# GpSimd ordering between the S5 block-diagonal fill and the clearing of the convolution shift buffers in the even mixer's input projection

A Trainium2 kernel in raw Bass, reviewed for correctness before it was run.

## The reference

~~~python
import math
import jax, jax.numpy as jnp
from jax import lax
import numpy as np
D_MODEL = 1024
BATCH = 1
SEQ = 512
DEPTH = 2
N_EVEN = (DEPTH + 1) // 2
N_ODD = DEPTH // 2
ALPHA = (2.0 * DEPTH) ** 0.25
BETA = (8.0 * DEPTH) ** -0.25
LN_EPS = 1e-5
NEG_INF = -1e30
D_S5 = D_MODEL // 2
S5_GROUP = 16
S5_GROUPS = D_S5 // S5_GROUP
S5_STATE = 64
DT_MIN = 0.001
DT_MAX = 0.1
D_CONV = D_MODEL // 2
CONV_WIDTH = 31
EVEN_IN = D_S5 + 2 * D_CONV
HEAD_DIM = 64
N_HEADS = D_MODEL // HEAD_DIM
N_KV_HEADS = 4
GQA = N_HEADS // N_KV_HEADS
CMP_LEN = 32
CMP_STRIDE = 16
SEL_LEN = 64
N_SELECT = 16
WINDOW = 512
Q_BLOCK = 64
FORCE_BONUS = 1e4
ROPE_THETA = 10000.0
Q_WIDTH = N_HEADS * HEAD_DIM
KV_WIDTH = N_KV_HEADS * HEAD_DIM
GATE_WIDTH = 3 * N_HEADS
ODD_IN = Q_WIDTH + 6 * KV_WIDTH + GATE_WIDTH
N_EXPERTS = 64
TOP_K = 8
D_EXPERT = D_MODEL // 4
D_SHARED = D_MODEL // 4
ROUTE_SCALE = 2.5
EXPERT_BLOCK = 128
kernel_name = "s5_conformer_nsa_moe_hybrid"
def layer_norm(x, g, b):
    xf = x.astype(jnp.float32)
    mu = xf.mean(-1, keepdims=True)
    var = jnp.square(xf - mu).mean(-1, keepdims=True)
    return ((xf - mu) * lax.rsqrt(var + LN_EPS) * g + b).astype(x.dtype)
def rope(t, pos):
    half = HEAD_DIM // 2
    inv = ROPE_THETA ** (-jnp.arange(half, dtype=jnp.float32) / half)
    ang = pos.astype(jnp.float32)[:, None] * inv[None, :]
    cos, sin = jnp.cos(ang)[None, :, None, :], jnp.sin(ang)[None, :, None, :]
    t1, t2 = t[..., :half], t[..., half:]
    return jnp.concatenate([t1 * cos - t2 * sin, t1 * sin + t2 * cos], axis=-1).astype(t.dtype)
def masked_softmax(s, mask):
    p = jax.nn.softmax(jnp.where(mask, s.astype(jnp.float32), NEG_INF), axis=-1)
    return jnp.where(mask, p, 0.0)
def _complex_affine_combine(e1, e2):
    a1r, a1i, b1r, b1i = e1
    a2r, a2i, b2r, b2i = e2
    return (a2r * a1r - a2i * a1i,
            a2r * a1i + a2i * a1r,
            a2r * b1r - a2i * b1i + b2r,
            a2r * b1i + a2i * b1r + b2i)
def s5_branch(u, lam_re, lam_im, log_dt, b_re, b_im, c_re, c_im, d_skip, w_glu, b_glu):
    f32 = jnp.float32
    bsz, seq, _ = u.shape
    u = u.astype(f32).reshape(bsz, seq, S5_GROUPS, S5_GROUP)
    lam_re, lam_im = lam_re.astype(f32), lam_im.astype(f32)
    dt = jnp.exp(log_dt.astype(f32))[:, None]
    decay = jnp.exp(lam_re * dt)
    a_re, a_im = decay * jnp.cos(lam_im * dt), decay * jnp.sin(lam_im * dt)
    den = lam_re ** 2 + lam_im ** 2
    f_re = ((a_re - 1.0) * lam_re + a_im * lam_im) / den
    f_im = (a_im * lam_re - (a_re - 1.0) * lam_im) / den
    b_re, b_im = b_re.astype(f32), b_im.astype(f32)
    bb_re = f_re[..., None] * b_re - f_im[..., None] * b_im
    bb_im = f_re[..., None] * b_im + f_im[..., None] * b_re
    bu_re = jnp.einsum('blgh,gph->blgp', u, bb_re)
    bu_im = jnp.einsum('blgh,gph->blgp', u, bb_im)
    shp = bu_re.shape
    _, _, x_re, x_im = lax.associative_scan(
        _complex_affine_combine,
        (jnp.broadcast_to(a_re, shp), jnp.broadcast_to(a_im, shp), bu_re, bu_im), axis=1)
    y = (jnp.einsum('blgp,ghp->blgh', x_re, c_re.astype(f32))
         - jnp.einsum('blgp,ghp->blgh', x_im, c_im.astype(f32))
         + d_skip.astype(f32) * u)
    y = jax.nn.gelu(y.reshape(bsz, seq, D_S5))
    return y * jax.nn.sigmoid(y @ w_glu.astype(f32) + b_glu.astype(f32))
def conv_branch(v, cv_w, cv_b, ln_g, ln_b):
    val, gate = jnp.split(v, 2, axis=-1)
    h = val * jax.nn.sigmoid(gate)
    h = lax.conv_general_dilated(h, cv_w[:, None, :].astype(h.dtype), (1,), [(CONV_WIDTH - 1, 0)],
                                 dimension_numbers=('NWC', 'WIO', 'NWC'),
                                 feature_group_count=D_CONV) + cv_b
    return jax.nn.silu(layer_norm(h, ln_g, ln_b))
def even_mixer(x, w_in, b_in, lam_re, lam_im, log_dt, b_re, b_im, c_re, c_im, d_skip,
               w_glu, b_glu, cv_w, cv_b, cv_ln_g, cv_ln_b, w_out):
    h = x @ w_in + b_in
    y_a = s5_branch(h[..., :D_S5], lam_re, lam_im, log_dt, b_re, b_im, c_re, c_im,
                    d_skip, w_glu, b_glu).astype(x.dtype)
    y_b = conv_branch(h[..., D_S5:], cv_w, cv_b, cv_ln_g, cv_ln_b)
    return jnp.concatenate([y_a, y_b], axis=-1) @ w_out
def compress(t, w, pe):
    seq = t.shape[1]
    n_cmp = (seq - CMP_LEN) // CMP_STRIDE + 1
    idx = np.arange(n_cmp)[:, None] * CMP_STRIDE + np.arange(CMP_LEN)[None, :]
    tb = t[:, idx]
    return jnp.einsum('bnlhd,lde->bnhe', tb + pe[:, None, :], w)
def nsa_mixer(x, w_in, cmp_w_k, cmp_w_v, cmp_pe_k, cmp_pe_v, w_out):
    bsz, seq, _ = x.shape
    n_q = seq // Q_BLOCK
    n_cmp = (seq - CMP_LEN) // CMP_STRIDE + 1
    n_sb = seq // SEL_LEN
    n_sel = min(N_SELECT, n_sb)
    pos = jnp.arange(seq)
    sizes = [Q_WIDTH] + [KV_WIDTH] * 6 + [GATE_WIDTH]
    q, kc, vc, ks, vs, kw, vw, gl = jnp.split(x @ w_in, np.cumsum(sizes)[:-1].tolist(), axis=-1)
    kv = lambda t: t.reshape(bsz, seq, N_KV_HEADS, HEAD_DIM)
    q = rope(q.reshape(bsz, seq, N_HEADS, HEAD_DIM), pos) * (HEAD_DIM ** -0.5)
    kc, ks, kw = rope(kv(kc), pos), rope(kv(ks), pos), rope(kv(kw), pos)
    vc, vs, vw = kv(vc), kv(vs), kv(vw)
    gates = jax.nn.sigmoid(gl.astype(jnp.float32)).astype(x.dtype)
    k_cmp = compress(kc, cmp_w_k, cmp_pe_k)
    v_cmp = compress(vc, cmp_w_v, cmp_pe_v)
    cmp_end = jnp.arange(n_cmp) * CMP_STRIDE + CMP_LEN - 1
    c_start = np.arange(n_cmp) * CMP_STRIDE
    s_start = np.arange(n_sb) * SEL_LEN
    overlap = jnp.asarray(((c_start[:, None] < s_start[None, :] + SEL_LEN)
                           & (c_start[:, None] + CMP_LEN > s_start[None, :])).astype(np.float32))
    k_sb = ks.reshape(bsz, n_sb, SEL_LEN, N_KV_HEADS, HEAD_DIM).transpose(0, 3, 1, 2, 4)
    v_sb = vs.reshape(bsz, n_sb, SEL_LEN, N_KV_HEADS, HEAD_DIM).transpose(0, 3, 1, 2, 4)
    k_wp = jnp.pad(kw, ((0, 0), (WINDOW, 0), (0, 0), (0, 0)))
    v_wp = jnp.pad(vw, ((0, 0), (WINDOW, 0), (0, 0), (0, 0)))
    b_idx = jnp.arange(bsz)[:, None, None, None]
    h_idx = jnp.arange(N_KV_HEADS)[None, :, None, None]
    blk = jnp.arange(n_sb)
    sel_off = jnp.arange(SEL_LEN)
    win_off = jnp.arange(WINDOW + Q_BLOCK)
    def query_block(args):
        qb, gb, q0 = args
        t = q0 + jnp.arange(Q_BLOCK)
        p_c = masked_softmax(jnp.einsum('bqhgd,bnhd->bhgqn', qb, k_cmp),
                             cmp_end[None, :] <= t[:, None])
        o_c = jnp.einsum('bhgqn,bnhd->bqhgd', p_c.astype(qb.dtype), v_cmp)
        imp = jnp.einsum('bhgqn,ns->bhqs', p_c, overlap)
        cur = t // SEL_LEN
        allowed = blk[None, :] <= cur[:, None]
        forced = (blk[None, :] == 0) | (blk[None, :] == cur[:, None]) | (blk[None, :] == cur[:, None] - 1)
        score = jnp.where(allowed, imp + FORCE_BONUS * forced, -1.0)
        top, idx = lax.top_k(score, n_sel)
        k_sel = k_sb[b_idx, h_idx, idx].reshape(bsz, N_KV_HEADS, Q_BLOCK, n_sel * SEL_LEN, HEAD_DIM)
        v_sel = v_sb[b_idx, h_idx, idx].reshape(bsz, N_KV_HEADS, Q_BLOCK, n_sel * SEL_LEN, HEAD_DIM)
        kpos = (idx[..., None] * SEL_LEN + sel_off).reshape(bsz, N_KV_HEADS, Q_BLOCK, n_sel * SEL_LEN)
        m_s = jnp.repeat(top >= 0, SEL_LEN, axis=-1) & (kpos <= t[:, None])
        p_s = masked_softmax(jnp.einsum('bqhgd,bhqkd->bhgqk', qb, k_sel), m_s[:, :, None])
        o_s = jnp.einsum('bhgqk,bhqkd->bqhgd', p_s.astype(qb.dtype), v_sel)
        k_w = lax.dynamic_slice_in_dim(k_wp, q0, WINDOW + Q_BLOCK, axis=1)
        v_w = lax.dynamic_slice_in_dim(v_wp, q0, WINDOW + Q_BLOCK, axis=1)
        wpos = q0 - WINDOW + win_off
        dist = t[:, None] - wpos[None, :]
        m_w = (wpos[None, :] >= 0) & (dist >= 0) & (dist < WINDOW)
        p_w = masked_softmax(jnp.einsum('bqhgd,bkhd->bhgqk', qb, k_w), m_w)
        o_w = jnp.einsum('bhgqk,bkhd->bqhgd', p_w.astype(qb.dtype), v_w)
        return gb[..., 0:1] * o_c + gb[..., 1:2] * o_s + gb[..., 2:3] * o_w
    q_blocks = q.reshape(bsz, n_q, Q_BLOCK, N_KV_HEADS, GQA, HEAD_DIM).swapaxes(0, 1)
    g_blocks = gates.reshape(bsz, n_q, Q_BLOCK, N_KV_HEADS, GQA, 3).swapaxes(0, 1)
    starts = jnp.arange(n_q, dtype=jnp.int32) * Q_BLOCK
    o = lax.map(query_block, (q_blocks, g_blocks, starts))
    return o.swapaxes(0, 1).reshape(bsz, seq, Q_WIDTH) @ w_out
def moe(x, router_w, router_b, w_gate, w_up, w_down, s_gate, s_up, s_down):
    bsz, seq, d = x.shape
    n = bsz * seq
    xt = x.reshape(n, d)
    scores = jax.nn.sigmoid(xt.astype(jnp.float32) @ router_w.astype(jnp.float32))
    _, idx = lax.top_k(scores + router_b.astype(jnp.float32), TOP_K)
    gate = jnp.take_along_axis(scores, idx, axis=1)
    gate = gate / gate.sum(-1, keepdims=True) * ROUTE_SCALE
    n_assign = n * TOP_K
    flat_e = idx.reshape(-1)
    flat_tok = jnp.arange(n_assign, dtype=jnp.int32) // TOP_K
    order = jnp.argsort(flat_e)
    e_sorted = flat_e[order]
    counts = jnp.bincount(flat_e, length=N_EXPERTS)
    padded = (counts + EXPERT_BLOCK - 1) // EXPERT_BLOCK * EXPERT_BLOCK
    pad_end = jnp.cumsum(padded)
    pad_start = pad_end - padded
    start = jnp.cumsum(counts) - counts
    dest = pad_start[e_sorted] + jnp.arange(n_assign) - start[e_sorted]
    n_rows = -(-n_assign // EXPERT_BLOCK) * EXPERT_BLOCK + N_EXPERTS * EXPERT_BLOCK
    n_blk = n_rows // EXPERT_BLOCK
    row_tok = jnp.full((n_rows,), n, jnp.int32).at[dest].set(flat_tok[order])
    row_gate = jnp.zeros((n_rows,), jnp.float32).at[dest].set(gate.reshape(-1)[order]).astype(x.dtype)
    blk_exp = jnp.minimum(jnp.searchsorted(pad_end, jnp.arange(n_blk) * EXPERT_BLOCK, side='right'),
                          N_EXPERTS - 1)
    x_pad = jnp.concatenate([xt, jnp.zeros((1, d), xt.dtype)], axis=0)
    def expert_rows(args):
        tok, g, e = args
        xb = x_pad[tok]
        h = jax.nn.silu(xb @ w_gate[e]) * (xb @ w_up[e])
        return (h @ w_down[e]) * g[:, None]
    y_rows = lax.map(expert_rows, (row_tok.reshape(n_blk, EXPERT_BLOCK),
                                   row_gate.reshape(n_blk, EXPERT_BLOCK), blk_exp))
    routed = jnp.zeros((n + 1, d), x.dtype).at[row_tok].add(y_rows.reshape(n_rows, d))[:n]
    shared = (jax.nn.silu(xt @ s_gate) * (xt @ s_up)) @ s_down
    return (routed + shared).reshape(bsz, seq, d)
def setup_inputs(seed: int = 0) -> dict:
    key = jax.random.key(seed)
    keys = iter(jax.random.split(key, 48))
    f32 = jnp.float32
    nrm = lambda shape, scale: jax.random.normal(next(keys), shape, f32) * scale
    NE, NO, G, P, HC = N_EVEN, N_ODD, S5_GROUPS, S5_STATE, S5_GROUP
    d_mix = D_S5 + D_CONV
    return {
        "x": nrm((BATCH, SEQ, D_MODEL), 1.0),
        "ev_w_in": nrm((NE, D_MODEL, EVEN_IN), D_MODEL ** -0.5),
        "ev_b_in": nrm((NE, EVEN_IN), 0.02),
        "s5_lam_re": -0.5 + nrm((NE, G, P), 0.01),
        "s5_lam_im": math.pi * jnp.arange(P, dtype=f32) + nrm((NE, G, P), 0.01),
        "s5_log_dt": jax.random.uniform(next(keys), (NE, G), f32, math.log(DT_MIN), math.log(DT_MAX)),
        "s5_b_re": nrm((NE, G, P, HC), (2.0 * HC) ** -0.5),
        "s5_b_im": nrm((NE, G, P, HC), (2.0 * HC) ** -0.5),
        "s5_c_re": nrm((NE, G, HC, P), P ** -0.5),
        "s5_c_im": nrm((NE, G, HC, P), P ** -0.5),
        "s5_d": nrm((NE, G, HC), 1.0),
        "s5_w_glu": nrm((NE, D_S5, D_S5), D_S5 ** -0.5),
        "s5_b_glu": nrm((NE, D_S5), 0.02),
        "cv_w": nrm((NE, CONV_WIDTH, D_CONV), CONV_WIDTH ** -0.5),
        "cv_b": nrm((NE, D_CONV), 0.02),
        "cv_ln_g": 1.0 + nrm((NE, D_CONV), 0.02),
        "cv_ln_b": nrm((NE, D_CONV), 0.02),
        "ev_w_out": nrm((NE, d_mix, D_MODEL), d_mix ** -0.5 * BETA),
        "od_w_in": nrm((NO, D_MODEL, ODD_IN), D_MODEL ** -0.5),
        "cmp_w_k": nrm((NO, CMP_LEN, HEAD_DIM, HEAD_DIM), (CMP_LEN * HEAD_DIM) ** -0.5),
        "cmp_w_v": nrm((NO, CMP_LEN, HEAD_DIM, HEAD_DIM), (CMP_LEN * HEAD_DIM) ** -0.5),
        "cmp_pe_k": nrm((NO, CMP_LEN, HEAD_DIM), 0.1),
        "cmp_pe_v": nrm((NO, CMP_LEN, HEAD_DIM), 0.1),
        "od_w_out": nrm((NO, Q_WIDTH, D_MODEL), Q_WIDTH ** -0.5 * BETA),
        "ln1_g": 1.0 + nrm((DEPTH, D_MODEL), 0.02),
        "ln1_b": nrm((DEPTH, D_MODEL), 0.02),
        "ln2_g": 1.0 + nrm((DEPTH, D_MODEL), 0.02),
        "ln2_b": nrm((DEPTH, D_MODEL), 0.02),
        "router_w": nrm((DEPTH, D_MODEL, N_EXPERTS), D_MODEL ** -0.5),
        "router_b": nrm((DEPTH, N_EXPERTS), 0.01),
        "ex_w_gate": nrm((DEPTH, N_EXPERTS, D_MODEL, D_EXPERT), D_MODEL ** -0.5),
        "ex_w_up": nrm((DEPTH, N_EXPERTS, D_MODEL, D_EXPERT), D_MODEL ** -0.5),
        "ex_w_down": nrm((DEPTH, N_EXPERTS, D_EXPERT, D_MODEL), D_EXPERT ** -0.5 * BETA),
        "sh_w_gate": nrm((DEPTH, D_MODEL, D_SHARED), D_MODEL ** -0.5),
        "sh_w_up": nrm((DEPTH, D_MODEL, D_SHARED), D_MODEL ** -0.5),
        "sh_w_down": nrm((DEPTH, D_SHARED, D_MODEL), D_SHARED ** -0.5 * BETA),
    }
def reference(x, ev_w_in, ev_b_in, s5_lam_re, s5_lam_im, s5_log_dt, s5_b_re, s5_b_im, s5_c_re,
              s5_c_im, s5_d, s5_w_glu, s5_b_glu, cv_w, cv_b, cv_ln_g, cv_ln_b, ev_w_out,
              od_w_in, cmp_w_k, cmp_w_v, cmp_pe_k, cmp_pe_v, od_w_out,
              ln1_g, ln1_b, ln2_g, ln2_b, router_w, router_b, ex_w_gate, ex_w_up, ex_w_down,
              sh_w_gate, sh_w_up, sh_w_down):
    h = x
    for layer in range(DEPTH):
        i = layer // 2
        if layer % 2 == 0:
            mix = even_mixer(h, ev_w_in[i], ev_b_in[i], s5_lam_re[i], s5_lam_im[i], s5_log_dt[i],
                             s5_b_re[i], s5_b_im[i], s5_c_re[i], s5_c_im[i], s5_d[i],
                             s5_w_glu[i], s5_b_glu[i], cv_w[i], cv_b[i], cv_ln_g[i], cv_ln_b[i],
                             ev_w_out[i])
        else:
            mix = nsa_mixer(h, od_w_in[i], cmp_w_k[i], cmp_w_v[i], cmp_pe_k[i], cmp_pe_v[i],
                            od_w_out[i])
        h = layer_norm(ALPHA * h + mix, ln1_g[layer], ln1_b[layer])
        ffn = moe(h, router_w[layer], router_b[layer], ex_w_gate[layer], ex_w_up[layer],
                  ex_w_down[layer], sh_w_gate[layer], sh_w_up[layer], sh_w_down[layer])
        h = layer_norm(ALPHA * h + ffn, ln2_g[layer], ln2_b[layer])
    return h
_drawn_inputs = setup_inputs
def setup_inputs(seed=0):
    import zlib
    import numpy as np
    out = dict(_drawn_inputs(seed))
    spreads = {}
    factors = {'ev_b_in': 3.154,
     's5_lam_re': 200.0,
     's5_b_glu': 8.0,
     'cv_ln_g': 3.087,
     'cv_ln_b': 3.298,
     'cmp_pe_k': 200.0,
     's5_lam_im': 29.152,
     's5_log_dt': 30.576,
     's5_b_re': 31.976,
     's5_b_im': 31.312,
     's5_c_re': 28.112,
     's5_c_im': 37.472}
    for name, (base, spread) in spreads.items():
        noise = np.random.default_rng([zlib.crc32(name.encode()), seed]).standard_normal(out[name].shape)
        drawn = base * np.exp(spread * noise) if base else spread * noise
        out[name] = __import__('jax').numpy.asarray(drawn.astype(out[name].dtype))
    for name, factor in factors.items():
        out[name] = (out[name] * factor).astype(out[name].dtype)
    return out
~~~

## The kernel before

This version failed with a data race:

~~~text
RaceCondition: Serialization hazard (Pool instruction with Q7 core 0 writing SBUF partitions 64-79 then Pool instruction with Q7 core 4 writing SBUF partitions 64-79): the earlier instruction is Pool instruction #13 and engine Pool is only synchronized with Pool instructions through #9 when the current instruction issues; two Q7 cores both reading, or both writing, the same 16 SBUF partitions at the same time can corrupt data and hang the Pool engine (seen on trn2 hardware). Make the Pool engine wait for the earlier instruction's completion before it issues the current one.
Earlier instruction:
I-133 :  PL TensorCopy out=[dt.float32@even_bdiag_set+65584:[[1024, 64], [64, 16], [1, 16]]] in=[dt.float32@even_b_set+33024:[[512, 64], [1, 256]]]  update:S[evin_bdiag_ready]++1
Current instruction:
I-135 :  PL Memset wait:S[evin_product_done]>=4 out=[dt.float32@wide_set:[[8192, 128], [540, 4], [1, 30]]] mode=Const constant=0  update:S[evin_cleared]++1
~~~

Parts that the change does not touch are left out, as marked.

~~~python
from contextlib import ExitStack
import numpy as np
from concourse import mybir
from concourse.bass import IndirectOffsetOnAxis, ds
BF16 = mybir.dt.bfloat16
F32, F32R, U32, I32 = mybir.dt.float32, mybir.dt.float32r, mybir.dt.uint32, mybir.dt.int32
ALU, ACT, AX = mybir.AluOpType, mybir.ActivationFunctionType, mybir.AxisListType
class Names:
    pass
P = 128
SEQ, D, NT = 512, 1024, 4
KC = D // P
E, TOPK, DE = 64, 8, 256
HC = DE // P
ALPHA, EPS, ROUTE_SCALE = 4.0 ** 0.25, 1e-5, 2.5
HP = P // 2
STEPS, SLOTS = 3, 4
MIN_ROUNDS, MAX_ROUNDS = SEQ * TOPK // P // SLOTS, 32
NBT = 1 + SLOTS * (MAX_ROUNDS - 1) + 2
NBP = NBT + 2
FIRST = 0
NLIST = 10
TABLES = 5
class Part:
# ... lines 25 to 34 left out
    def sb(self, name, shape, dtype=F32):
        return self.stack.enter_context(self.nc.sbuf_tensor(f"{self.name}_{name}", shape, dtype))
    def ps(self, name, shape, dtype=F32):
        return self.stack.enter_context(self.nc.psum_tensor(f"{self.name}_{name}", shape, dtype))
    def sem(self, name):
        self.sems.append(self.nc.alloc_semaphore(f"{self.name}_{name}"))
# ... lines 41 to 58 left out
def moe_layer(nc, g, w, layer, out=None):
    with Part(nc, f"moe{layer}") as s:
# ... lines 61 to 121 left out
        ON_DVE, EARLY = (4, 4, 4, 5), 3
# ... lines 123 to 874 left out
HD, NH, NKV, WIN_ROWS = 64, 16, 4, 31
NCMP, CSTRIDE, CLEN = (SEQ - 32) // 16 + 1, 16, 32
def constant_table():
# ... lines 878 to 883 left out
    parts = {
        "ident": np.eye(P), "upto": p[:, None] <= p[None, :], "ones": np.ones((P, P)), "negones": -np.ones((P, P)),
        "rowno": np.repeat(p[:, None], P, 1), "slotno": np.repeat(p[None, :] + 1, P, 0),
        "thresholds": np.where((p == FIRST)[:, None], np.tile(np.concatenate([[-1.0], np.arange(1, 4) * P]), 2)[None, :],
# ... lines 888 to 890 left out
        "tokhi": np.arange(NT)[None, :] * P + p[:, None] // 16 * 16, "toklo": np.repeat(p[:, None] % 16, NT, 1),
        "rowhi": (np.arange(NT)[None, :] * P + p[:, None] // 16 * 16) * TOPK, "rowlo": np.repeat(p[:, None] % 16, NT, 1) * TOPK - 1,
        "negtrash": -(SEQ * TOPK + p[:, None]),
        "cos": np.cos(ang), "sin": np.sin(ang) * np.where(p[:, None] % HD < HD // 2, 1.0, -1.0),
        "causal": np.concatenate([np.zeros((P, (NT - 1) * P)), np.where(p[None, :] > p[:, None], 1e30, 0.0)], axis=1),
        "cmpmask": np.where(ends[None, None, :] > t, 1e30, 0.0).reshape(P, -1),
        "anycmp": (p[:, None] >= CLEN - 1),
    }
    table = np.concatenate([np.asarray(v, np.float32) for v in parts.values()], axis=1)
    at, where = 0, {}
    for k, v in parts.items():
        where[k] = (at, at + v.shape[1])
        at += v.shape[1]
    return np.ascontiguousarray(table), where
def load_constants(nc, g, const_dram, where):
    cs = nc.alloc_sbuf_tensor("const_sb", [P, const_dram.shape[1]], F32)
    g.c = {k: cs[:, a:b] for k, (a, b) in where.items()}
    g.const_sb = cs
def make_wide(nc, g):
    g.wide = nc.alloc_sbuf_tensor("wide", [P, KC, D], F32)
    g.wide_landed = nc.alloc_semaphore("wide_landed")
    loads = []
    def load_wide(sp, source):
        loads.append(source)
        sp.dma_start(g.wide[:], source).then_inc(g.wide_landed, 16)
    def wait_wide(pe):
        pe.wait_ge(g.wide_landed, 16 * len(loads))
    def wide_value():
        return 16 * len(loads)
    g.load_wide, g.wait_wide, g.wide_value = load_wide, wait_wide, wide_value
class Norm:
    def __init__(self, s, g, tag, gamma, beta, scale, shift):
        self.g, self.gamma, self.beta = g, scale, shift
        self.gamma_dram, self.beta_dram = gamma, beta
        self.stats, self.mv = s.sb(f"{tag}_stats", [P, NT, 2, 6]), s.sb(f"{tag}_mv", [P, NT, 2])
        self.std, self.rstd, self.eps = s.sb(f"{tag}_std", [P, NT]), s.sb(f"{tag}_rstd", [P, NT]), s.sb(f"{tag}_eps", [P, 1])
        self.loaded, self.eps_ready = s.sem(f"{tag}_loaded"), s.sem(f"{tag}_eps_ready")
        self.mv_ready, self.std_ready, self.rstd_ready = s.sem(f"{tag}_mv_ready"), s.sem(f"{tag}_std_ready"), s.sem(f"{tag}_rstd_ready")
        self.centred, self.done = s.sem(f"{tag}_centred"), s.sem(f"{tag}_done")
        self.steps = Chain(s.sem(f"{tag}_dve_steps"))
    def load(self, sp):
        sp.dma_start(self.gamma[:], self.gamma_dram.partition_broadcast(P)).then_inc(self.loaded, 16)
        sp.dma_start(self.beta[:], self.beta_dram.partition_broadcast(P)).then_inc(self.loaded, 16)
    def wait_tile(self, engine, i):
        engine.wait_ge(self.done, i + 1)
    def dve_begin(self, dve):
        dve.memset(self.eps[:], EPS).then_inc(self.eps_ready, 1)
        dve.wait_ge(self.loaded, 32)
    def dve_tile(self, dve, i):
        for h in range(2):
            last = self.steps.mark(dve.bn_stats(self.stats[:, i, h, :], self.g.x[:, i, h * 512:(h + 1) * 512]))
        dve.wait_ge(self.steps.sem, last)
        dve.bn_aggr(self.mv[:, i, :], self.stats[:, i, :, :]).then_inc(self.mv_ready, 1)
        dve.wait_ge(self.mv_ready, i + 1)
        dve.scalar_tensor_tensor(self.g.x[:, i, :], self.g.x[:, i, :], self.mv[:, i, 0:1], self.gamma[:],
                                 ALU.subtract, ALU.mult).then_inc(self.centred, 1)
        dve.wait_ge(self.std_ready, i + 1)
        dve.reciprocal(self.rstd[:, i:i + 1], self.std[:, i:i + 1]).then_inc(self.rstd_ready, 1)
        dve.wait_ge(self.centred, i + 1)
        dve.wait_ge(self.rstd_ready, i + 1)
        dve.scalar_tensor_tensor(self.g.x[:, i, :], self.g.x[:, i, :], self.rstd[:, i:i + 1], self.beta[:],
                                 ALU.mult, ALU.add).then_inc(self.done, 1)
    def act_tile(self, act, i):
        act.wait_ge(self.eps_ready, 1)
        act.wait_ge(self.mv_ready, i + 1)
        act.activation(self.std[:, i:i + 1], self.mv[:, i, 1:2], ACT.Sqrt, bias=self.eps[:, 0:1]).then_inc(self.std_ready, 1)
DS5, G, GS, NS = 512, 32, 16, 64
TAPS, CT, PLAIN = 31, 4, 1
PAIRED = CT - PLAIN
NJ = G * NS // P
LC = P // GS
NCH = SEQ // LC
QP, NQ = P // 4, (TAPS + 1) // 4
HQ = SEQ + 4 * (NQ - 1)
QJ = NJ // 4
ROUND = 1.5 * 2.0 ** 23
TURN_HI, TURN_LO = 6.28125, 6.283185307179586 - 6.28125
TWO_PI = 6.283185
COLS = {}
for _name, _n in (("b_in", 12), ("b_glu", 4), ("cv_b", 4), ("ln_g", 4), ("ln_b", 4), ("taps", PAIRED * 4 * NQ), ("plain_taps", PLAIN * TAPS),
                  ("lam_re", NJ), ("lam_im", NJ), ("log_dt", NJ), ("skip", CT), ("power", LC + 1), ("chunk_time", NCH),
                  ("ident4", QP)):
    COLS[_name] = (sum(b - a for a, b in COLS.values()), sum(b - a for a, b in COLS.values()) + _n)
NCOLS = COLS["ident4"][1]
def even_layout(w):
    col = lambda v: np.ascontiguousarray(v.reshape(-1, P).T)
    state = lambda v: v.reshape(NJ, P).T
    across = lambda v: np.repeat(np.asarray(v, np.float32)[None, :], P, 0)
    taps = np.concatenate([w["cv_w"][0], np.zeros((1, DS5), np.float32)]).reshape(NQ, 4, CT, 4, QP)
    parts = [col(w["ev_b_in"][0]), col(w["s5_b_glu"][0]), col(w["cv_b"][0]), col(w["cv_ln_g"][0]), col(w["cv_ln_b"][0]),
             taps[:, :, :PAIRED].transpose(1, 4, 2, 3, 0).reshape(P, PAIRED * 4 * NQ),
             w["cv_w"][0].reshape(TAPS, CT, P)[:, PAIRED:].transpose(2, 1, 0).reshape(P, PLAIN * TAPS),
             state(w["s5_lam_re"][0]), state(w["s5_lam_im"][0]),
             state(np.repeat(w["s5_log_dt"][0][:, None], NS, 1)), col(w["s5_d"][0]),
             across(np.arange(LC + 1)), across(LC * np.arange(NCH)), np.tile(np.eye(QP, dtype=np.float32), (4, 1))]
    b = np.stack([w["s5_b_re"][0], w["s5_b_im"][0]])
    c = np.stack([w["s5_c_re"][0], w["s5_c_im"][0]])
    b = b.reshape(2, NJ, P, GS).transpose(2, 0, 1, 3)
    c = c.transpose(0, 1, 3, 2).reshape(2, NJ, P, GS).transpose(2, 0, 1, 3)
    return np.ascontiguousarray(np.concatenate(parts, axis=1)), np.ascontiguousarray(b), np.ascontiguousarray(c)
def even_mixer(nc, g, w, yT):
    with Part(nc, "even") as outer:
        e = Names()
        cols = outer.sb("cols", [P, NCOLS])
        e.cols = cols
        e.col = {k: cols[:, a:b] for k, (a, b) in COLS.items()}
        e.b, e.c = outer.sb("b", [P, 2, NJ, GS]), outer.sb("c", [P, 2, NJ, GS])
        e.bdiag = outer.sb("bdiag", [P, NJ, 2, 2 * GS])
        e.uT = outer.sb("uT", [P, CT, LC, NCH])
        e.u = outer.sb("u", [P, G, NCH])
        e.into = outer.sb("into", [P, NJ, 2, P])
        e.outof = [outer.sb(f"outof{k}", [P, NJ, LC + 1, GS]) for k in range(2)]
        e.kern = outer.sb("kern", [2 * GS, NJ, LC * GS])
        e.cosk, e.sink = outer.sb("cosk", [P, NJ, NCH]), outer.sb("sink", [P, NJ, NCH])
        e.decay = outer.sb("decay", [P, NJ, LC + 1])
        wide_flat = g.wide[:].rearrange("p k d -> p (k d)")
        first_shifts = outer.sb("first_shifts", [P, 2, 4, HQ])
        at = 4 * HQ
        e.shifts = [wide_flat[:, 0:at].rearrange("p (c x) -> p c x", c=4), first_shifts[:, 0], first_shifts[:, 1]]
        e.plain_h = wide_flat[:, at:at + TAPS - 1 + SEQ]
        at += TAPS - 1 + SEQ
        e.plain_sums = [wide_flat[:, at + SEQ * k:at + SEQ * (k + 1)] for k in range(2)]
        assert at + 2 * SEQ <= KC * DS5
        e.last_h = e.plain_h[:, 0:SEQ]
        e.shifted = [outer.sem(f"shifted{t}") for t in range(PAIRED)]
        e.staged = outer.sem("last_staged")
        even_in_project(nc, g, w, e)
        s5_and_conv(nc, g, e, yT)
        even_finish(nc, g, w, e, yT)
def even_in_project(nc, g, w, e):
    with Part(nc, "evin") as s:
        gates_in = s.sb("win", [P, KC, DS5])
        wide_flat = g.wide[:].rearrange("p k d -> p (k d)")
        win = [wide_flat[:, KC * DS5 * k:KC * DS5 * (k + 1)].rearrange("p (k f) -> p k f", k=KC) for k in range(2)] + [gates_in[:, :, :]]
        sig = s.sb("sig", [P, 2, SEQ])
        names = ("dt", "ld", "th", "km", "k", "r", "rho", "are", "aim", "den", "rden", "fre", "fim", "t1", "t2", "t3", "t4")
        v = {n: s.sb(n, [P, NJ]) for n in names}
        pw = {n: s.sb(n, [P, NJ, LC + 1]) for n in ("re", "im", "frac", "sin", "cos")}
        cre, cim, ctmp = (s.sb(n, [P, NJ, GS]) for n in ("cre", "cim", "ctmp"))
        tmp = [s.sb(f"tmp{k}", [P, QJ, LC + 1, GS]) for k in range(2)]
        mq = [s.sb(f"mq{k}", [P, 2, QJ, LC, GS]) for k in range(2)]
        bank = [s.ps(f"bank{k}", [P, 512]) for k in range(8)]
        win_landed, first_landed = [s.sem(f"win_landed{k}") for k in range(3)], s.sem("first_landed")
        cols_loaded, bc_loaded, cleared, bdiag_ready = s.sem("cols_loaded"), s.sem("bc_loaded"), s.sem("cleared"), s.sem("bdiag_ready")
        x_loaded = [s.sem(f"x_loaded{i}") for i in range(NT)]
        xt_done, xt_a, xt_v = s.sem("xt_done"), s.sem("xt_copied_act"), s.sem("xt_copied_dve")
        done, u_ready, u_stored, u_moved = s.sem("product_done"), s.sem("u_ready"), s.sem("u_stored"), s.sem("u_moved")
        sig_ready, h_ready = s.sem("sig_ready"), s.sem("h_ready")
        dt_ready, ldm_ready, decay_ready = s.sem("dt_ready"), s.sem("ldm_ready"), s.sem("decay_ready")
        fracm_ready, sinm_ready, frack_ready, sink_ready = s.sem("fracm_ready"), s.sem("sinm_ready"), s.sem("frack_ready"), s.sem("sink_ready")
        mq_ready, mt_done, mt_ready = s.sem("mq_ready"), s.sem("mt_done"), s.sem("mt_copied")
        outof_ready, kern_done, kern_ready = s.sem("outof_ready"), s.sem("kern_done"), s.sem("kern_copied")
        dve_steps = Chain(s.sem("dve_steps"))
        col = e.col
        block = s.stack.enter_context(nc.Block())
        conv_order = [CT - 1] + list(range(PAIRED))
        order = [0, 1, 2, 3] + [f for t in conv_order for f in (8 + t, 4 + t)]
        plain_taps = col["plain_taps"]
        plain_done, stage_ready = s.sem("plain_done"), s.sem("stage_ready")
        wide_turns = lambda t: t[:].rearrange("p j k -> p (j k)")
        @block.sync
        def _(sp):
            sp.dma_start(g.const_sb[:, 0:P], w["const_table"][:, 0:P]).then_inc(g.ident_loaded, 16)
            for i in range(NT):
                sp.dma_start(g.x[:, i, :], w["x"][0, i * P:(i + 1) * P, :]).then_inc(x_loaded[i], 16)
            src = w["ev_w_in"][0].rearrange("(p c) f -> p c f", c=KC)
            sp.dma_start(win[0][:, :, 0:2 * P], src[:, :, 0:2 * P]).then_inc(first_landed, 16)
            sp.dma_start(e.cols[:], w["columns"]).then_inc(cols_loaded, 16)
            for k in (0, 2, 1):
                lo = 0 if k else 2 * P
                sp.dma_start(win[k][:, :, lo:], src[:, :, k * 512 + lo:(k + 1) * 512]).then_inc(win_landed[k], 16)
                if k == 0:
                    sp.dma_start(e.b[:], w["b_states"]).then_inc(bc_loaded, 16)
                    sp.dma_start(e.c[:], w["c_states"]).then_inc(bc_loaded, 16)
            sp.dma_start(g.const_sb[:, P:], w["const_table"][:, P:]).then_inc(g.consts_loaded, 16)
            for n in range(CT):
                sp.wait_ge(u_ready, n + 1)
                sp.dma_start(g.u_dram[n * P:(n + 1) * P], e.uT[:, n]).then_inc(u_stored, 16)
            sp.wait_ge(u_stored, 16 * CT)
            for m in range(LC):
                sp.dma_start(e.u[GS * m:GS * m + GS], g.u_dram[:, LC - 1 - m, :].rearrange("(g h) k -> h g k", h=GS)).then_inc(u_moved, 16)
            sp.wait_ge(u_moved, 16 * LC)
            sp.wait_ge(g.consts_loaded, 16)
            sp.wait_ge(cleared, 8)
            for t in range(PAIRED - 1):
                sp.wait_ge(stage_ready, t + 1)
                store_shifts(sp, e, t, sig[:, (t + 1) % 2, :])
            for t in range(PAIRED - 1):
                sp.wait_ge(e.shifted[t], 16 * 16)
        @block.gpsimd
        def _(pool):
            pool.memset(e.bdiag[:], 0.0).then_inc(cleared, 1)
            for t in range(1, PAIRED):
                pool.memset(e.shifts[t][:, :, 0:TAPS - 1], 0.0).then_inc(cleared, 1)
                pool.memset(e.shifts[t][:, :, HQ - 1], 0.0).then_inc(cleared, 1)
            pool.wait_ge(cleared, 5)
            pool.wait_ge(bc_loaded, 32)
            for q in range(2):
                for k in range(2):
                    pool.tensor_copy(e.bdiag[HP * q:HP * q + HP, :, k, GS * q:GS * q + GS], e.b[HP * q:HP * q + HP, k]).then_inc(bdiag_ready, 1)
            pool.wait_ge(done, 4)
            pool.memset(e.shifts[0][:, :, 0:TAPS - 1], 0.0).then_inc(cleared, 1)
            pool.memset(e.shifts[0][:, :, HQ - 1], 0.0).then_inc(cleared, 1)
            pool.memset(e.plain_h[:, 0:TAPS - 1], 0.0).then_inc(cleared, 1)
        @block.tensor
        def _(pe):
            pe.wait_ge(g.ident_loaded, 16)
            for i in range(NT):
                pe.wait_ge(x_loaded[i], 16)
                if i >= 2:
                    pe.wait_ge(xt_a, i - 1)
                    pe.wait_ge(xt_v, i - 1)
                for n in range(KC):
                    mm = pe.transpose(bank[2 * (i % 2) + n // 4][:, (n % 4) * P:(n % 4 + 1) * P],
                                      g.x[:, i, :].rearrange("t (k c) -> t c k", c=KC)[:, n, :], g.c["ident"])
                mm.then_inc(xt_done, 1)
            pe.wait_ge(xt_a, 4)
            pe.wait_ge(xt_v, 4)
            def into_transposes(r):
                pe.wait_ge(mq_ready, r + 1)
                if r:
                    pe.wait_ge(mt_ready, 2 * r)
                for b in range(2):
                    for n in range(4):
                        j, k = (4 * b + n) // 2, n % 2
                        mm = pe.transpose(bank[b][:, n * P:(n + 1) * P], mq[r % 2][:, k, j].rearrange("p l h -> p (l h)"), g.c["ident"])
                mm.then_inc(mt_done, 1)
            def kernels(r):
                pe.wait_ge(outof_ready, r + 1)
                pe.wait_ge(mt_ready, 8)
                pe.wait_ge(bdiag_ready, 4)
                if r >= 2:
                    pe.wait_ge(kern_ready, r - 1)
                for n in range(QJ):
                    j = QJ * r + n
                    for k in range(2):
                        mm = pe.matmul(bank[r % 2][0:2 * GS, n * P:(n + 1) * P], e.bdiag[:, j, k, :],
                                       e.outof[k][:, j, 0:LC, :].rearrange("p l h -> p (l h)"), start=(k == 0), stop=(k == 1))
                mm.then_inc(kern_done, 1)
            for n, f in enumerate(order):
                if n == 0:
                    pe.wait_ge(first_landed, 16)
                if n in (2, 4, 5):
                    pe.wait_ge(win_landed[f // 4], 16)
                if 6 <= n < 10:
                    pe.wait_ge(u_ready, n - 5)
                elif n >= 10:
                    pe.wait_ge(h_ready, (n - 8) // 2)
                for k in range(KC):
                    mm = pe.matmul(bank[2 + n % 6][:, :], win[f // 4][:, k, f % 4 * P:(f % 4 + 1) * P], g.xT[:, k, :],
                                   start=(k == 0), stop=(k == KC - 1))
                mm.then_inc(done, 1)
                if 4 <= n < 8:
                    into_transposes(n - 4)
                elif n >= 8:
                    kernels(n - 8)
        @block.scalar
        def _(act):
            for i in range(NT):
                act.wait_ge(xt_done, i + 1)
                act.activation(g.xT[:, 0:4, i * P:(i + 1) * P], bank[2 * (i % 2)][:, :].rearrange("p (k t) -> p k t", k=4), ACT.Copy).then_inc(xt_a, 1)
            act.wait_ge(cols_loaded, 16)
            act.activation(v["dt"][:], col["log_dt"], ACT.Exp).then_inc(dt_ready, 1)
            act.wait_ge(ldm_ready, 1)
            act.activation(e.decay[:], pw["re"][:], ACT.Exp).then_inc(decay_ready, 1)
            act.wait_ge(fracm_ready, 1)
            act.activation(pw["sin"][:], pw["frac"][:], ACT.Sin, scale=-TWO_PI)
            act.activation(pw["cos"][:], pw["frac"][:], ACT.Sin, scale=-TWO_PI / 2).then_inc(sinm_ready, 1)
            act.wait_ge(frack_ready, 1)
            act.activation(e.sink[:], e.cosk[:], ACT.Sin, scale=-TWO_PI)
            act.activation(e.cosk[:], e.cosk[:], ACT.Sin, scale=-TWO_PI / 2).then_inc(sink_ready, 1)
            def copy_into(r):
                act.wait_ge(mt_done, r + 1)
                for b in range(2):
                    act.activation(e.into[:, QJ * r + 2 * b:QJ * r + 2 * b + 2].rearrange("p j c s -> p (j c s)"), bank[b][:, :],
                                   ACT.Copy).then_inc(mt_ready, 1)
            def copy_kernels(r):
                act.wait_ge(kern_done, r + 1)
                act.activation(e.kern[:, QJ * r:QJ * r + QJ].rearrange("h j c -> h (j c)"), bank[r % 2][0:2 * GS, :], ACT.Copy).then_inc(kern_ready, 1)
            for n, f in enumerate(order):
                if n < 4:
                    act.wait_ge(done, n + 1)
                    act.activation(e.uT[:, n].rearrange("p l k -> p k l"), bank[2 + n][:, :].rearrange("p (k l) -> p k l", l=LC),
                                   ACT.Identity, bias=col["b_in"][:, f:f + 1]).then_inc(u_ready, 1)
                elif n % 2 == 0:
                    t = (n - 4) // 2
                    act.wait_ge(done, n + 1)
                    if t >= 2:
                        act.wait_ge(h_ready, t - 1)
                    if t == CT - 1:
                        act.wait_ge(e.shifted[0], 16 * 16)
                    act.activation(sig[:, t % 2, :], bank[2 + n % 6][:, :], ACT.Sigmoid, bias=col["b_in"][:, f:f + 1]).then_inc(sig_ready, 1)
                if 4 <= n < 8:
                    copy_into(n - 4)
                elif n >= 8:
                    copy_kernels(n - 8)
        @block.vector
        def _(dve):
            for i in range(NT):
                dve.wait_ge(xt_done, i + 1)
                dve.tensor_copy(g.xT[:, 4:8, i * P:(i + 1) * P], bank[2 * (i % 2) + 1][:, :].rearrange("p (k t) -> p k t", k=4)).then_inc(xt_v, 1)
            link = lambda ins: dve_steps.link(dve, ins)
            mark = dve_steps.mark
            dve.wait_ge(cols_loaded, 16)
            dve.wait_ge(dt_ready, 1)
            mark(dve.tensor_tensor(v["th"][:], col["lam_im"], v["dt"][:], ALU.mult))
            link(dve.tensor_tensor(v["ld"][:], col["lam_re"], v["dt"][:], ALU.mult))
            powers = col["power"].unsqueeze(1).to_broadcast([P, NJ, LC + 1])
            dve.tensor_tensor(pw["re"][:], v["ld"][:].unsqueeze(2).to_broadcast([P, NJ, LC + 1]), powers, ALU.mult).then_inc(ldm_ready, 1)
            link(dve.tensor_scalar(v["km"][:], v["th"][:], 1.0 / 6.283185307179586, ROUND, ALU.mult, ALU.add))
            link(dve.tensor_scalar(v["k"][:], v["km"][:], -ROUND, None, ALU.add))
            link(dve.scalar_tensor_tensor(v["r"][:], v["k"][:], -TURN_HI, v["th"][:], ALU.mult, ALU.add))
            link(dve.scalar_tensor_tensor(v["r"][:], v["k"][:], -TURN_LO, v["r"][:], ALU.mult, ALU.add))
            link(dve.tensor_scalar(v["r"][:], v["r"][:], 1.0 / 6.283185307179586, 0.5, ALU.mult, ALU.min))
            link(dve.tensor_scalar(v["rho"][:], v["r"][:], -0.5, None, ALU.max))
            link(dve.tensor_tensor(pw["im"][:], v["rho"][:].unsqueeze(2).to_broadcast([P, NJ, LC + 1]), powers, ALU.mult))
            link(dve.tensor_scalar(pw["frac"][:], pw["im"][:], ROUND, None, ALU.add))
            dve.scalar_tensor_tensor(pw["frac"][:], pw["frac"][:], -ROUND, pw["im"][:], ALU.add, ALU.subtract).then_inc(fracm_ready, 1)
            link(dve.tensor_tensor(e.sink[:], v["rho"][:].unsqueeze(2).to_broadcast([P, NJ, NCH]),
                                   col["chunk_time"].unsqueeze(1).to_broadcast([P, NJ, NCH]), ALU.mult))
            link(dve.tensor_scalar(e.cosk[:], e.sink[:], ROUND, None, ALU.add))
            dve.scalar_tensor_tensor(e.cosk[:], e.cosk[:], -ROUND, e.sink[:], ALU.add, ALU.subtract).then_inc(frack_ready, 1)
            dve.wait_ge(decay_ready, 1)
            dve.wait_ge(sinm_ready, 1)
            link(dve.tensor_tensor(pw["cos"][:], pw["cos"][:], pw["cos"][:], ALU.mult))
            link(dve.tensor_scalar(pw["cos"][:], pw["cos"][:], -2.0, 1.0, ALU.mult, ALU.add))
            mark(dve.tensor_tensor(pw["im"][:], e.decay[:], pw["sin"][:], ALU.mult))
            link(dve.tensor_tensor(pw["re"][:], e.decay[:], pw["cos"][:], ALU.mult))
            def into_tables(r):
                quarter = slice(QJ * r, QJ * r + QJ)
                shape = [P, QJ, LC, GS]
                bre, bim = (e.b[:, k, quarter, :].unsqueeze(2).to_broadcast(shape) for k in range(2))
                are, aim = (pw[n][:, quarter, 0:LC].unsqueeze(3).to_broadcast(shape) for n in ("re", "im"))
                if r >= 2:
                    dve.wait_ge(mt_done, r - 1)
                t = tmp[0][:, :, 0:LC, :]
                t2 = tmp[1][:, :, 0:LC, :]
                mark(dve.tensor_tensor(mq[r % 2][:, 0], bre, are, ALU.mult))
                mark(dve.tensor_tensor(t, bim, aim, ALU.mult))
                mark(dve.tensor_tensor(mq[r % 2][:, 1], bre, aim, ALU.mult))
                link(dve.tensor_tensor(t2, bim, are, ALU.mult))
                mark(dve.tensor_tensor(mq[r % 2][:, 0], mq[r % 2][:, 0], t, ALU.subtract))
                link(dve.tensor_tensor(mq[r % 2][:, 1], mq[r % 2][:, 1], t2, ALU.add))
                dve.sem_inc(mq_ready, 1)
            def outof_tables(r):
                quarter = slice(QJ * r, QJ * r + QJ)
                shape = [P, QJ, LC + 1, GS]
                c0, c1 = (t[:, quarter, :].unsqueeze(2).to_broadcast(shape) for t in (cre, cim))
                are, aim = (pw[n][:, quarter, :].unsqueeze(3).to_broadcast(shape) for n in ("re", "im"))
                p0, p1 = (e.outof[k][:, quarter] for k in range(2))
                mark(dve.tensor_tensor(p0, c0, are, ALU.mult))
                mark(dve.tensor_tensor(tmp[0][:], c1, aim, ALU.mult))
                mark(dve.tensor_tensor(p1, c0, aim, ALU.mult))
                link(dve.tensor_tensor(tmp[1][:], c1, are, ALU.mult))
                mark(dve.tensor_tensor(p0, p0, tmp[0][:], ALU.subtract))
                link(dve.scalar_tensor_tensor(p1, p1, -1.0, tmp[1][:], ALU.mult, ALU.subtract))
                dve.sem_inc(outof_ready, 1)
            dve.wait_ge(bc_loaded, 32)
            for r in range(2):
                into_tables(r)
            lre, lim = col["lam_re"], col["lam_im"]
            a_re, a_im = pw["re"][:, :, 1], pw["im"][:, :, 1]
            mark(dve.tensor_scalar(v["are"][:], a_re, -1.0, None, ALU.add))
            mark(dve.tensor_tensor(v["t1"][:], lre, lre, ALU.mult))
            link(dve.tensor_tensor(v["t2"][:], lim, lim, ALU.mult))
            link(dve.tensor_tensor(v["den"][:], v["t1"][:], v["t2"][:], ALU.add))
            mark(dve.reciprocal(v["rden"][:], v["den"][:]))
            mark(dve.tensor_tensor(v["t1"][:], v["are"][:], lre, ALU.mult))
            mark(dve.tensor_tensor(v["t2"][:], a_im, lim, ALU.mult))
            mark(dve.tensor_tensor(v["t3"][:], a_im, lre, ALU.mult))
            link(dve.tensor_tensor(v["t4"][:], v["are"][:], lim, ALU.mult))
            mark(dve.tensor_tensor(v["t1"][:], v["t1"][:], v["t2"][:], ALU.add))
            link(dve.tensor_tensor(v["t3"][:], v["t3"][:], v["t4"][:], ALU.subtract))
            mark(dve.tensor_tensor(v["fre"][:], v["t1"][:], v["rden"][:], ALU.mult))
            link(dve.tensor_tensor(v["fim"][:], v["t3"][:], v["rden"][:], ALU.mult))
            fre, fim = (f[:].unsqueeze(2).to_broadcast([P, NJ, GS]) for f in (v["fre"], v["fim"]))
            mark(dve.tensor_tensor(cre[:], e.c[:, 0], fre, ALU.mult))
            mark(dve.tensor_tensor(ctmp[:], e.c[:, 1], fim, ALU.mult))
            link(dve.tensor_tensor(cim[:], e.c[:, 0], fim, ALU.mult))
            link(dve.tensor_tensor(cre[:], cre[:], ctmp[:], ALU.subtract))
            link(dve.tensor_tensor(ctmp[:], e.c[:, 1], fre, ALU.mult))
            link(dve.tensor_tensor(cim[:], cim[:], ctmp[:], ALU.add))
            def gated(turn, out, ready=None):
                n, t = 5 + 2 * turn, conv_order[turn]
                dve.wait_ge(done, n + 1)
                dve.wait_ge(sig_ready, turn + 1)
                dve.scalar_tensor_tensor(out, bank[2 + n % 6][:, :], col["b_in"][:, 4 + t:5 + t], sig[:, turn % 2, :],
                                         ALU.add, ALU.mult).then_inc(h_ready, 1)
                if ready is not None:
                    dve.wait_ge(h_ready, turn + 1)
                    dve.sem_inc(ready, 1)
            def plain_conv(first, end):
                sums = e.plain_sums
                for n in range(first, end):
                    shifted, tap = e.plain_h[:, n:n + SEQ], plain_taps[:, n:n + 1]
                    if n == 0:
                        dve.wait_ge(cleared, 8)
                        dve.wait_ge(h_ready, 1)
                        dve.tensor_scalar(sums[0], shifted, tap, col["cv_b"][:, CT - 1:CT], ALU.mult, ALU.add).then_inc(plain_done, 1)
                    elif n == 1:
                        dve.tensor_scalar(sums[1], shifted, tap, None, ALU.mult).then_inc(plain_done, 1)
# ... lines 1292 to 1316 left out
def s5_and_conv(nc, g, e, yT):
    with Part(nc, "s5") as s:
        HALF = NJ // 2
# ... lines 1320 to 1535 left out
QCOL, KC_COL, VC_COL, KS_COL, VS_COL, KW_COL, VW_COL, GL_COL, ODD_IN = 0, 1024, 1280, 1536, 1792, 2048, 2304, 2560, 2608
SCALE = HD ** -0.5
def odd_layout(w):
# ... lines 1539 to 1541 left out
    tables = np.concatenate([np.tile(w[k][0].T, (2, 1)) for k in ("cmp_pe_k", "cmp_pe_v")], axis=1)
    return np.ascontiguousarray(win), wout, np.ascontiguousarray(tables)
def odd_mixer(nc, g, w, yT):
    units = 8 * NT
    with Part(nc, "odd") as s:
# ... lines 1547 to 1589 left out
        NR = len(roped_tiles)
# ... lines 1591 to 1955 left out
def program(nc, w, out, where):
    g = Names()
    g.h_dram = [nc.dram_tensor(f"h{layer}", (SEQ, D), F32, kind="Internal").ap() for layer in range(2)]
    g.y_dram = [nc.dram_tensor(f"y{layer}", (SEQ * TOPK, D), F32, kind="Internal").ap() for layer in range(2)]
    g.u_dram, g.y_s5_dram = (nc.dram_tensor(k, (DS5, LC, NCH), F32, kind="Internal").ap() for k in ("u_s5", "y_s5"))
    load_constants(nc, g, w["const_table"], where)
    g.x = nc.alloc_sbuf_tensor("x_sb", [P, NT, D], F32)
    g.xT = nc.alloc_sbuf_tensor("xT", [P, KC, SEQ], F32)
    make_wide(nc, g)
    g.ident_loaded, g.consts_loaded, g.x_loaded = (nc.alloc_semaphore(k) for k in ("ident_loaded", "consts_loaded", "x_loaded"))
# ... lines 1966 to 1969 left out
AS_THEY_ARE = ["x", "ev_w_in", "s5_w_glu", "ev_w_out", "cmp_w_k", "cmp_w_v", "ln1_g", "ln1_b", "ln2_g", "ln2_b", "router_w",
               "router_b", "sh_w_gate", "sh_w_up", "sh_w_down"]
def kernel(**inputs):
# ... lines 1973 to 1981 left out
    ins = {k: nc.dram_tensor(f"in_{k}", v.shape, mybir.dt.from_np(v.dtype), kind="ExternalInput").ap() for k, v in arrays.items()}
    out = nc.dram_tensor("out", (1, SEQ, D), F32, kind="ExternalOutput").ap()
# ... lines 1984 to 1987 left out
~~~

## The change

The even mixer's input projection has the Pool engine fill `e.bdiag` with four 64-partition copies. Once the first four projection matmuls have released `win[0]`, Pool clears the padding columns of `e.shifts[0]` and `e.plain_h`, which live in the wide buffer. The change makes Pool wait for all four copies to complete before it issues those full-width clears. The eight Q7 cores are then never split differently over the same partitions by two instructions in flight.

~~~diff
--- before.py
+++ after.py
@@ -1087,8 +1087,9 @@
             pool.wait_ge(bc_loaded, 32)
             for q in range(2):
                 for k in range(2):
                     pool.tensor_copy(e.bdiag[HP * q:HP * q + HP, :, k, GS * q:GS * q + GS], e.b[HP * q:HP * q + HP, k]).then_inc(bdiag_ready, 1)
+            pool.wait_ge(bdiag_ready, 4)
             pool.wait_ge(done, 4)
             pool.memset(e.shifts[0][:, :, 0:TAPS - 1], 0.0).then_inc(cleared, 1)
             pool.memset(e.shifts[0][:, :, HQ - 1], 0.0).then_inc(cleared, 1)
             pool.memset(e.plain_h[:, 0:TAPS - 1], 0.0).then_inc(cleared, 1)
~~~

## The check

The check is the build for the chip, then a run in the instruction-level simulator with its race detector on. The run must end, and the outputs must be finite and agree with the reference within bounds. The ways it can end:

A. it passes
B. a data race: two accesses to the same memory (SBUF, PSUM or DRAM) that nothing orders, a PSUM bank conflict among them
C. a semaphore race: a wait that different increments can meet, or an increment or clear that is not ordered with a wait and can change what the wait sees
D. deadlock or hang: instructions wait on each other for ever, whether the build finds the cycle, the simulator stops, or the run times out
E. NaN or inf turns up in an output or on the way
F. wrong values: finite, but they differ from the reference by more than the check allows
G. a read of memory that was never written or still holds another tile's data, or an access out of bounds
H. the build refuses the kernel: no space, an operand or instruction that the hardware rules do not allow, or a check of the builder such as low-precision accumulation
I. the chip stops the program with an error

## The review, before the run

**The reported hazard.** The earlier instruction writes `even_bdiag_set+65584`. That is 64·1024 + 48, so partition 64, `k=1`, column 16: the last copy, `q=1, k=1`. Its operand starts at partition 64, and the message puts Q7 core 0 on partitions 64-79. The later memset covers 128 partitions, so core 4 takes 64-79. The Trainium skill's GPSIMD Engine Reference says consecutive Pool instructions are no barrier between cores.

**Does the new wait cover it?** `bdiag_ready` receives one increment from each of four copies (`q` in 0..1, `k` in 0..1) and nothing else visible raises it. `pool.wait_ge(bdiag_ready, 4)` can therefore be met only when all four are complete. The last copy is Pool #13, the one named in the message. The same idiom already works one step earlier: `pool.wait_ge(cleared, 5)` follows five memsets, and the message credits Pool with synchronisation through #9, just before the copies #10-#13.

**Other Pool pairs in this block.**
- The five opening memsets all start at partition 0 over 128 partitions, so their core mapping is the same.
- Memsets to copies: ordered by `cleared >= 5`.
- Among the copies: `q=0` puts cores 0-3 on partitions 0-63 and `q=1` puts cores 0-3 on 64-127. No two cores share a 16-partition group, for writes to `e.bdiag` or reads of `e.b`.
- The last three memsets are again full width.

**Semaphore counts.** `cleared` reaches 1 + 4 = 5, then 8. SP and DVE wait for 8. PE also waits for `bdiag_ready >= 4`; a second waiter on a monotonic semaphore is harmless.

**Deadlock.** The copies need only `cleared >= 5` and `bc_loaded >= 32`. The latter comes from two SP loads queued before any SP wait. `done >= 4` needs x, `win[0]` and the transposes, none of which waits on Pool. The new wait adds no cycle.

**Wide buffer reuse.** `shifts[0]` takes columns 0-2159, `plain_h` 2160-2701 and `plain_sums` 2702-3725. All lie inside `win[0]` (0-4095). Only products 0-3 read `win[0]`, so `done >= 4` frees it. PE waited for `first_landed` and `win_landed[0]`, so the loads are ordered too. Turn 0 of `gated` needs `done >= 6`, and the plain convolution reads only after `cleared >= 8` and `h_ready >= 1`.

**PSUM banks.** Products use `bank[2 + n % 6]`. Reuse at n = 6..9 waits for `u_ready` 1..4, and at n = 10, 11 for `h_ready >= 1`. Kernel products use banks 0 and 1 after `mt_ready >= 8`, with `kern_ready >= r - 1` on reuse. These are sound.

**Staging.** SP writes shifts only after `cleared >= 8` and `stage_ready`. ACT reuses `sig[:, 1]` in turn 3 after `e.shifted[0] >= 256`. This is consistent with `store_shifts` raising 16 completions, though that body is not shown.

**Values and bounds.** `bdiag` is cleared in full, then filled at `[64q:64q+64, :, k, 16q:16q+16]` from `e.b[..., k]`, both [64, 16, 16]. Each group's input rows therefore meet only its own states. The scaled `log_dt` makes `dt` zero or very small. `den` stays positive because `lam_re` is near -100, so no division by zero appears. The change alters no value, shape or allocation.

**Least trust.** The earlier run stopped at this hazard, so everything later in that run is unproven for this version. The hidden Pool work in `s5_and_conv`, `moe_layer` and `odd_mixer` could contain another partial-partition instruction followed by a full-width one. The hidden tail of the DVE stream sets the order of `gated`, `outof_tables` and `stage_ready`. Nothing visible points to a fault there.

Chances: A 0.77, B 0.10, C 0.02, D 0.02, E 0.01, F 0.04, G 0.02, H 0.01, I 0.01.

Forecast: A

## The result

The version passed the check. It also gave the right result on a Trainium2 chip.

## Why

**The reported pair.** In code order the four copies into `e.bdiag` come first. The memset of `e.shifts[0][:, :, 0:TAPS - 1]` follows them.

The output offset 65584 is 64·1024 + 48, which is partition 64, `k=1`, column 16. The input offset 33024 is 64·512 + 256, which again gives `q=1, k=1`. So Pool #13 is the last copy.

That copy starts at partition 64, and the message gives core 0 partitions 64-79. The memset starts at partition 0 over 128 partitions, so core 4 takes 64-79. Two cores could then write the same partitions at once, although the tensors differ.

**Why the old wait did not help.** `pool.wait_ge(done, 4)` counts PE products 0-3. PE asks for the copies only in `kernels`, with `pe.wait_ge(bdiag_ready, 4)`, and calls it only from n = 8. The fourth product therefore says nothing about the copies. The failing run agrees: Pool was synchronised only through #9 at that memset.

**Why the new wait does.** `bdiag_ready` gets one increment from each of four copies and none elsewhere in the code shown. `pool.wait_ge(bdiag_ready, 4)` can be met only after all four complete, #13 included. The two versions differ in this line alone: the earlier one failed on this pair, and this one passed.

**Slips that would have broken it (not run).**
- A wait for 2 could be met by the `q=0` copies alone, which leaves both `q=1` copies open.
- A wait for 5 would never be met. Pool would stop, `cleared` would stay at 5, and `sp.wait_ge(cleared, 8)` would hang.
- The same line placed before the copies would make Pool wait for its own later work.

**Other Pool pairs.** `pool.wait_ge(cleared, 5)` stands between the five full-width memsets and the copies, and the message's "through #9" fits it. Among the copies, `q=0` uses partitions 0-63 and `q=1` uses 64-127, so no two cores meet. The three closing memsets share one core mapping.

**No cycle.** The copies need `bc_loaded >= 32`. SP issues both of those loads before its first wait. `done >= 4` depends on the transposes and `win[0]`, and neither waits for Pool.

**Reuse of the wide buffer.** `win[0]` covers columns 0-4095. `shifts[0]`, `plain_h` and `plain_sums` end at column 3725. Products 0-3 are the only readers of `win[0]`, so `pool.wait_ge(done, 4)` is still needed beside the new wait. Without it the clears could overwrite weights still in use (not run).

**What the evidence does not settle.** Agreement with the reference tests the contents of `e.bdiag` only weakly. `s5_log_dt` is scaled by 30.576, so by arithmetic `dt` is at most about exp(-70.4), near 3e-31. The reference's state contribution is then negligible beside the skip term. The race detector decides the ordering, not the output values.

The failing run stopped at the first hazard. This pass shows that none of the Pool work after it trips the detector, but the omitted lines cannot be explained line by line.

## On a chip

A simulator pass leaves open the true timing of the eight Q7 cores and of the engines around them; this version also gave the right result on a Trainium2 chip, though one right result does not by itself prove an ordering. The tool message says overlap of this kind can corrupt data and hang the Pool engine, and the Trainium skill's GPSIMD Engine Reference says consecutive Pool instructions do not hold the cores together. Safety here therefore rests on the `bdiag_ready` wait in the code.

## The review in hindsight

The forecast was right. The deciding step decoded the message's offset to the `q=1, k=1` copy and then counted that "`bdiag_ready` receives one increment from each of four copies", so a wait for 4 must cover Pool #13. Checking the remaining Pool pairs by core mapping, and tracing the copies' inputs for a cycle, found no further Pool-on-Pool conflict and no cycle through the new wait in the visible code.

One point was left short. The review noted that the scaled `log_dt` makes `dt` "zero or very small", but drew nothing from it; the division by zero was ruled out through `lam_re`. The small `dt` means that the output comparison hardly tests what lies in `e.bdiag`. This does not alter the forecast.

## What to carry to other kernels

When Pool instructions with different start partitions or partition counts follow one another, work out which Q7 core serves each group of 16 partitions. If two cores both read, or both write, one group, put a wait for the earlier instruction's completion between them, even when the tensors differ. Count the increments so that the wait can be met only by all the earlier instructions. A wait on another engine's progress helps only if that progress depends, directly or through further engines, on a wait for the Pool work to complete.
